# A change to a kernel

A Trainium2 kernel in Tile for eight cores. Each change is traced through the code before it is run; then its result is given, and at the end why.

## The inputs

From the reference program:

~~~python
D_MODEL = 1024
BATCH = 1
SEQ = 128
DEPTH = 1
DEC_BATCH = 1
DEC_SEQ = 512
PAST_LEN = 256
GRID_W = 64
POS_BASE = 10000.0
EPS = 1e-6
HG_HEADS = 4
HG_DK = 128
HG_DV = 128
HG_WIDTH = HG_HEADS * HG_DV
HG_CHUNK = 16
SG_GROUPS = 4
SG_WIDTH = 512
SG_GROUP_DIM = SG_WIDTH // SG_GROUPS
SG_CHUNK = 128
POOL_WINDOWS = (2, 4, 8, 16)
POOL_WIDTH = 512
POOL_GROUP_DIM = POOL_WIDTH // len(POOL_WINDOWS)
N_BRANCH = 3
IN_COLS = 5 * HG_WIDTH + 2 * SG_WIDTH + POOL_WIDTH + N_BRANCH * D_MODEL
D_FF = 2816
CONV_WIDTH = 3
N_MOD = 6
kernel_name = "hybrid_hgrn2_sgmlp_pool_diffusion_step"
_drawn_inputs = setup_float32
def setup_float32(seed: int = 0) -> dict:
    key = jax.random.key(0)
    ks = jax.random.split(key, 32)
    f32 = jnp.float32
    nrm = lambda k, shape, s: jax.random.normal(k, shape, f32) * s
    D = D_MODEL
    return {
        'x_prompt': nrm(ks[0], (BATCH, SEQ, D), 1.0),
        'x_sample': nrm(ks[1], (DEC_BATCH, DEC_SEQ, D), 1.0),
        'c': nrm(ks[2], (DEC_BATCH, D), 1.0),
        'state_hgrn': nrm(ks[3], (DEC_BATCH, DEPTH, 2, HG_HEADS, HG_DK, HG_DV), 0.5),
        'c_ctx': nrm(ks[4], (D,), 1.0),
        'norm_mix': 1.0 + nrm(ks[5], (DEPTH, D), 0.05),
        'norm_ffn': 1.0 + nrm(ks[6], (DEPTH, D), 0.05),
        'w_ada': nrm(ks[7], (DEPTH, D, N_MOD * D), 0.5 * D ** -0.5),
        'b_ada': nrm(ks[8], (DEPTH, N_MOD * D), 0.02),
        'w_in': nrm(ks[9], (DEPTH, D, IN_COLS), D ** -0.5),
        'lb_logits': nrm(ks[10], (DEPTH, 2, HG_WIDTH), 0.5),
        'hg_norm': 1.0 + nrm(ks[11], (DEPTH, HG_DV), 0.05),
        'w_branch_hg': nrm(ks[12], (DEPTH, HG_WIDTH, D), HG_WIDTH ** -0.5),
        'w_branch_sg': nrm(ks[13], (DEPTH, SG_WIDTH, D), SG_WIDTH ** -0.5),
        'w_branch_pool': nrm(ks[14], (DEPTH, POOL_WIDTH, D), POOL_WIDTH ** -0.5),
        'w_out': nrm(ks[15], (DEPTH, D, D), D ** -0.5),
        'sg_norm': 1.0 + nrm(ks[16], (DEPTH, SG_WIDTH), 0.05),
        'sg_w': nrm(ks[17], (DEPTH, SG_GROUPS, SG_CHUNK, SG_CHUNK), SG_CHUNK ** -0.5),
        'sg_b': 1.0 + nrm(ks[18], (DEPTH, SG_GROUPS, SG_CHUNK), 0.1),
        'pool_w': nrm(ks[19], (DEPTH, len(POOL_WINDOWS), POOL_GROUP_DIM, POOL_GROUP_DIM), POOL_GROUP_DIM ** -0.5),
        'pool_scale': 1.0 + nrm(ks[20], (DEPTH, POOL_WIDTH), 0.1),
        'ffn_up': nrm(ks[21], (DEPTH, D, 2 * D_FF), D ** -0.5),
        'ffn_conv_w': nrm(ks[22], (DEPTH, CONV_WIDTH, 2 * D_FF), CONV_WIDTH ** -0.5),
        'ffn_conv_b': nrm(ks[23], (DEPTH, 2 * D_FF), 0.02),
        'ffn_down': nrm(ks[24], (DEPTH, D_FF, D), D_FF ** -0.5),
        'final_norm': 1.0 + nrm(ks[25], (D,), 0.05),
    }
def setup_float32(seed=0):
    import zlib
    import numpy as np
    out = dict(_drawn_inputs(seed))
    spreads = {}
    factors = {'state_hgrn': 25.202,
     'norm_ffn': 4.078,
     'hg_norm': 8.0,
     'sg_norm': 8.0,
     'sg_b': 5.271,
     'pool_scale': 4.014,
     'ffn_conv_b': 8.0}
    for name, (base, spread) in spreads.items():
        noise = np.random.default_rng([zlib.crc32(name.encode()), seed]).standard_normal(out[name].shape)
        drawn = base * np.exp(spread * noise) if base else spread * noise
        out[name] = __import__('jax').numpy.asarray(drawn.astype(out[name].dtype))
    for name, factor in factors.items():
        out[name] = (out[name] * factor).astype(out[name].dtype)
    return out
def setup_inputs():
    return {k: jnp.asarray(v).astype(jnp.bfloat16) for k, v in setup_float32(0).items()}
~~~

## The kernel

This version passes the check below. Parts that the changes do not touch are left out, as marked.

~~~python
import numpy as np
import ml_dtypes
import concourse.bass as bass
from concourse import mybir
F32 = mybir.dt.float32
BF = mybir.dt.bfloat16
U16 = mybir.dt.uint16
I32 = mybir.dt.int32
AF = mybir.ActivationFunctionType
ALU = mybir.AluOpType
G8 = [list(range(8))]
D = 1024
EPS = 1e-6
NLEV = 7
def input_shard_spec():
    return {}
def _consts():
    bf = ml_dtypes.bfloat16
    t = np.arange(128)
    s_, t_ = np.meshgrid(t, t, indexing="ij")
    T = np.zeros((NLEV + 2, 128, 128), np.float32)
    M = np.zeros((6, 128, 32), np.uint16)
    for lv in range(NLEV):
        B = 128 >> lv
        m = (t_ // B) * B + B // 2 - 1
        right = (t_ % B) >= B // 2
        T[lv] = np.where(right, (s_ > m) & (s_ <= t_), (s_ > t_) & (s_ <= m))
    T[NLEV] = s_ <= t_
    T[NLEV + 1] = s_ > t_
    u, v = np.meshgrid(np.arange(32), np.arange(32), indexing="ij")
    for n, B in enumerate((32, 16, 8, 4, 2)):
        M[n] = np.tile((u // B == v // B) & (u % B < B // 2) & (v % B >= B // 2), (4, 1))
    M[5] = np.tile(u == v, (4, 1))
# ... lines 34 to 44 left out
        def full(n):
            a = np.zeros((n, n), np.float32)
            for q in range(n):
                lo, hi = max(q - w // 2, 0), min(q + w // 2, n)
                a[lo:hi, q] = 1.0 / (hi - lo)
                a[q, q] -= 1.0
            return a
# ... lines 52 to 62 left out
def kernel(tc, ins, outs):
# ... lines 64 to 67 left out
    c_id = nc.inline_tensor(np.eye(128).astype(ml_dtypes.bfloat16))
    sp = nc.sync.partition_id()
    vp = nc.vector.partition_id()
    toff = (nc.tensor.partition_id() % 2) * 256
    V, A, P, T = nc.vector, nc.scalar, nc.gpsimd, nc.tensor
    NT, NM = (NLEV + 2) * 128, 6 * 32
    SET6 = "natural_log_exp_and_others"
    def dep(a, b, sync=False):
        tc.add_manual_dep(a.ins, b.ins.name, mybir.DependencyInfo(
            mybir.DependencyClass.Sync if sync else mybir.DependencyClass.NoSync, mybir.DependencyReason.DATA),
            reason="order")
    last = {}
    def load(out, in_, after=None, eng=None):
        eng = eng or nc.sync
        i = eng.dma_start(out=out, in_=in_)
        if id(eng) in last:
            dep(i, last[id(eng)])
        last[id(eng)] = i
        if after is not None:
            dep(i, after, True)
        return i
    import contextlib
    st = contextlib.ExitStack()
    with st:
# ... lines 92 to 98 left out
        xo = p0.tile([80, D], BF, name="xo")
        pos_t = p0.tile([80, D], BF, name="pos_t")
        rowsA = cp.tile([16, 128], BF, name="rowsA")
        idt = cp.tile([128, 128], BF, name="idt")
        load(xo[0:64, :], ins["x_sample"][0].rearrange("(j r i) d -> r j i d", j=4, r=8)[
            bass.ds(sp, 1), :, :, :].rearrange("a j i d -> (a j) i d"))
        load(xo[64:80, :], ins["x_prompt"][0][bass.ds(sp * 16, 16), :])
        load(pos_t[:], c_pos[bass.ds(sp, 1), :, :].rearrange("a p f -> p (a f)"))
        load(rowsA[0:8, :], ins["c_ctx"].rearrange("(a b) -> a b", b=128), eng=nc.scalar)
        load(rowsA[8:16, :], ins["c"][0].rearrange("(a b) -> a b", b=128), eng=nc.scalar)
        load(idt[:], c_id[:, :], eng=nc.scalar)
        pre6 = A.preload_act_table_set(SET6)
        dep(pre6, last[id(nc.scalar)])
        wada_v = ins["w_ada"][0].rearrange("(k p) c -> p k c", p=128)
        wadaA = wp.tile([128, 8, 256], BF, name="wadaA")
        load(wadaA[:], wada_v[:, :, bass.ds(sp * 256, 256)])
        badaA = cp.tile([1, 256], BF, name="badaA")
        load(badaA[:], ins["b_ada"][:, bass.ds(sp * 256, 256)])
        rows = cp.tile([64, 128], BF, name="rows")
        RO = {}
# ... lines 119 to 125 left out
        NR = r0
        win = ins["w_in"][0].rearrange("(k p) c -> p k c", p=128)
        wf = wp.tile([128, 8, 128], BF, name="wf")
        wq = wp.tile([128, 8, 128], BF, name="wq")
        wi = wp.tile([128, 8, 320], BF, name="wi")
        wg = wp.tile([128, 8, 512], BF, name="wg")
        hs = sp // 2
        ds_ = sp % 2
        load(wf[:], win[:, :, bass.ds(hs * 128 + ds_ * 512 + 512, 128)])
        CA = cp.tile([128, NT + NM + 128 + 768], U16, name="CA")
        Tt = CA[:, 0:NT].bitcast(BF).rearrange("p (l f) -> p l f", f=128)
        Mt = CA[:, NT:NT + NM].rearrange("p (l f) -> p l f", f=32)
        causal = CA[:, NT + NM:NT + NM + 128].bitcast(BF)
        bandt = CA[:, NT + NM + 128:].bitcast(BF).rearrange("p (l f) -> p l f", f=128)
        load(wq[:], win[:, :, bass.ds(hs * 128, 128)])
        load(wi[:, :, 0:128], win[:, :, bass.ds(hs * 128 + 1536, 128)])
        ones = cp.tile([128, 128], BF, name="ones")
        V.memset(ones[:], 1.0)
        eps = cp.tile([128, 1], F32, name="eps")
        V.memset(eps[:], EPS)
        def gather(src, dst, pat="R p f -> S p R f"):
            with tc.collective(replica_groups=G8, shared_outs=[dst], sems=1) as cc:
                inc = cc.remote_dma_broadcast_einops(dst, src, remote_sem=cc.sems[0], repeat=pat)
                cc.wait_inc(cc.sems[0], inc, acquire=[dst])
        def a2a(src, dst, pat="R p S f -> S p R f"):
            with tc.collective(replica_groups=G8, shared_outs=[dst], sems=1) as cc:
                inc = cc.remote_dma_broadcast_einops(dst, src, remote_sem=cc.sems[0], rearrange=pat)
                cc.wait_inc(cc.sems[0], inc, acquire=[dst])
        def bc(ap, n):
            return ap.unsqueeze(2).to_broadcast([ap.shape[0], ap.shape[1], n])
        vec = cp.tile([128, 64], F32, name="vec")
        hT_own = None
        xT = wk.tile([128, 8, 80], F32, name="xT")
        hT = wk.tile([128, 8, 640], BF, name="hT", tag="hT")
        cw = cp.tile([128, 6, 4], F32, name="cw")
        wsT = cp.tile([128, 128], BF, name="wsT")
        bcol = cp.tile([128, 1], F32, name="bcol")
        modA = wk.tile([128, 2, 8, 2], F32, name="modA")
        modB = wk.tile([128, 4, 8, 2], F32, name="modB")
        sc = wk.tile([128, 8, 2], BF, name="sc")
        A1 = wk.tile([128, 8, 2], F32, name="A1")
        xf = wk.tile([80, D], BF, name="xf")
        xgr = [p0.tile([128, 8, 328 - 8 * h], BF, name=f"xg{h}") for h in range(2)]
        xgs = [t[:, :, 0:320].rearrange("p r (k t) -> p r k t", k=4) for t in xgr]
        xhTs = [wk.tile([128, 328 - 8 * h], BF, name=f"xhT{h}") for h in range(2)]
        with tc.psum_pool(name="ps0", bufs=1) as ps0:
            pr = ps0.tile([128, 16], BF, name="pr")
            T.transpose(pr[:], rowsA[:], idt[:16, :16])
            vc = wk.tile([128, 16], F32, name="vc")
            ivc = V.tensor_copy(vc[:], pr[:])
            ec = wk.tile([128, 16], F32, name="ec")
# ... lines 177 to 185 left out
            sq = p0.tile([80, D], BF, name="sq")
            ss = wk.tile([80, 1], F32, name="ss")
# ... lines 188 to 191 left out
            xh = p0.tile([80, D], BF, name="xh")
            pm = ps0.tile([128, 2, 2], F32, name="pm")
            for m in range(2):
                for k in range(8):
                    T.matmul(pm[:, m, :], lhsT=wadaA[:, k, m * 128:m * 128 + 128], rhs=sc[:, k, :], start=k == 0, stop=False)
                T.matmul(pm[:, m, :], lhsT=badaA[:, m * 128:m * 128 + 128], rhs=ones[0:1, 0:2], start=False, stop=True)
            pmf = pm[:].rearrange("p m s -> p (m s)")
            V.tensor_copy(xhTs[0][:, 320:324], pmf)
            V.tensor_tensor(xhTs[0][:, 324:328], pmf, xhTs[0][:, 320:324], op=ALU.subtract)
            for h in range(2):
                V.tensor_scalar(xh[:, h * 512:h * 512 + 512], xf[:, h * 512:h * 512 + 512], ss[:], None, op0=ALU.mult)
                px = ps0.tile([128, 4, 80], BF, name=f"px{h}")
                for k in range(4):
                    ipx = T.transpose(px[:, k, :], xh[:, (h * 4 + k) * 128:(h * 4 + k + 1) * 128], idt[:80, :80])
                ixh = V.tensor_copy(xhTs[h][:, 0:320], px[:].rearrange("p k t -> p (k t)"))
                gather(xhTs[h][:], xgr[h][:])
            pv = ps0.tile([128, 64], BF, name="pv")
            i_ = T.transpose(pv[:, :NR], rows[:NR, :], idt[:NR, :NR])
            dep(i_, ipx)
            wt0 = ps0.tile([128, 512], F32, name="wt0")
            for _ in range(7):
                i_ = T.matmul(wt0[:], lhsT=idt[:], rhs=wadaA[:].rearrange("p a c -> p (a c)")[:, bass.ds(toff, 512)], start=True, stop=True)
                dep(i_, ipx)
            prev = i_
            ivec = V.tensor_copy(vec[:, :NR], pv[:, :NR])
# ... lines 217 to 220 left out
            for k in range(8):
# ... lines 222 to 226 left out
                A.activation(hT[:, k, 512:640].rearrange("p (r i) -> p r i", r=8), xg[:, :, k % 4, 64:80],
                             AF.Identity, scale=A1[:, k, 0:1], bias=modA[:, 0, k, 0:1])
            load(CA[:, 0:NT + NM + 128], c_all[bass.ds(sp, 1), :, 0:NT + NM + 128].rearrange("a p f -> p (a f)"), after=mods_i[1])
            for k_, off in enumerate((2560, 3072, 3584)):
                load(wi[:, :, 128 + 64 * k_:192 + 64 * k_], win[:, :, bass.ds(sp * 64 + off, 64)])
            s0 = cp.tile([128, 128], BF, name="s0")
            load(s0[:], ins["state_hgrn"].rearrange("b l e h k v -> (b l e h) k v")[
                bass.ds(ds_ * 4 + hs, 1), :, :].rearrange("a k v -> k (a v)"))
            load(CA[:, NT + NM + 128:], c_all[bass.ds(sp, 1), :, NT + NM + 128:].rearrange("a p f -> p (a f)"))
            load(wg[:, :, 384:512], win[:, :, bass.ds(hs * 128 + 2048, 128)])
            for gi in (2, 0, 1):
                load(wg[:, :, gi * 128:gi * 128 + 128], win[:, :, bass.ds(sp * 128 + 4096 + gi * 1024, 128)])
            wadaB = wp.tile([128, 8, 512], BF, name="wadaB")
            sgw = cp.tile([128, 128], BF, name="sgw")
            load(sgw[:], ins["sg_w"][0][bass.ds(hs, 1), :, :].rearrange("a t s -> t (a s)"))
            rows2 = cp.tile([1, 128], BF, name="rows2")
            load(rows2[:], ins["sg_b"][0][bass.ds(hs, 1), :])
            vgain = cp.tile([128, 64], BF, name="vgain")
            load(vgain[:], ins["sg_norm"][0][bass.ds(sp * 64, 64)].partition_broadcast(128))
            crows = cp.tile([4, 704], BF, name="crows")
            cwv = ins["ffn_conv_w"][0].rearrange("w (a c) -> w a c", a=2)
            load(crows[0:3, :].rearrange("w (a c) -> w a c", a=2), cwv[:, :, bass.ds(sp * 352, 352)])
            load(crows[3:4, :].rearrange("w (a c) -> w a c", a=2),
                 ins["ffn_conv_b"].rearrange("w (a c) -> w a c", a=2)[:, :, bass.ds(sp * 352, 352)])
        sq_st.close()
        s2 = contextlib.ExitStack()
        p2 = s2.enter_context(tc.sbuf_pool(name="p2", bufs=1, reuse_waits="tile"))
        o_snd = wk.tile([128, 8, 80], BF, name="o_snd")
        o_rcv = wk.tile([128, 8, 80], BF, name="o_rcv")
        sg_snd = wk.tile([64, 8, 80], BF, name="sg_snd")
        sg_rcv = wk.tile([64, 8, 80], BF, name="sg_rcv")
        pz_snd = wk.tile([128, 8, 128], BF, name="pz_snd")
        pz_rcv = wk.tile([128, 8, 128], BF, name="pz_rcv")
        P.memset(pz_snd[64:128, :, 48:128], 0.0)
        g_snd = wk.tile([128, 3, 8, 80], BF, name="g_snd")
        thg = wk.tile([128, 3, 8, 80], BF, name="thg")
        hgate = wk.tile([128, 4, 80], F32, name="hgate")
        merged = wk.tile([128, 8, 80], BF, name="merged")
        A2 = wk.tile([128, 8, 2], F32, name="A2")
        wsg = wb.tile([64, 8, D], BF, name="wsg")
        wpl = wb.tile([64, 8, 128], BF, name="wpl")
        wbp = wb.tile([128, 4, D], BF, name="wbp")
        wbh = wb.tile([128, 4, D], BF, name="wbh")
        wo = wb.tile([128, 8, D], BF, name="wo")
        wu = wp.tile([128, 8, 2, 352], BF, name="wu")
        wd = wp.tile([128, 3, D], BF, name="wd")
        with tc.psum_pool(name="psX", bufs=1) as psX, tc.psum_pool(name="psB", bufs=2) as psB:
            zf = psX.tile([128, 5, 128], F32, name="zf", tag="x")
            zqs = psB.tile([128, 512], F32, name="zqs", tag="w")
            zqp = psB.tile([128, 128], F32, name="zqp", tag="w")
            for h in range(2):
# ... lines 278 to 282 left out
                for k in range(h * 4, h * 4 + 4):
                    for j in range(5):
                        i_ = T.matmul(zf[:, j, :], lhsT=hT[:, k, j * 128:j * 128 + 128], rhs=wf[:, k, :],
                                      start=k == 0 and j in (0, 4), stop=k == 7 and j in (3, 4))
                        dep(i_, prev)
                        prev = i_
            eq = p2.tile([128, 640], F32, name="eq")
# ... lines 290 to 292 left out
            e = p2.tile([128, 5, 128], F32, name="e")
# ... lines 294 to 297 left out
            L = p2.tile([128, 5, 128], F32, name="L")
            A.activation(L[:], e[:], AF.Ln, bias=1.0)
            Lb = p2.tile([128, 5, 128], BF, name="Lb")
            iLb = V.tensor_copy(Lb[:], L[:])
            f = p2.tile([128, 5, 128], F32, name="f")
            A.activation(f[:], L[:], AF.Exp, scale=-1.0)
            ktok = p2.tile([128, 5, 128], BF, name="ktok")
            V.tensor_tensor(ktok[:], e[:], f[:], op=ALU.mult)
            A.activation(eq[:], eq[:], AF.Exp, scale=-1.0)
            PM = p2.tile([128, 2, 640], BF, name="PM")
            q1 = vp % 2
            def slot(e_, lo, hi):
                return PM[:, bass.ds(e_, 1), lo:hi].rearrange("p a t -> p (a t)")
            for src, lo, hi in ((zqs, 0, 512), (zqp, 512, 640)):
                V.scalar_tensor_tensor(slot(1 - q1, lo, hi), src[:], float(128 ** -0.5), eq[:, lo:hi], op0=ALU.mult, op1=ALU.mult)
            pk = psB.tile([128, 5, 128], BF, name="pk", tag="w")
            for j in range(5):
                T.transpose(pk[:, j, :], ktok[:, j, :], idt[:])
            V.tensor_copy(slot(q1, 0, 640), pk[:].rearrange("p j t -> p (j t)"))
            Eall = p2.tile([128, NLEV + 1, 640], BF, name="Eall")
            Ev = []
            for l0, l1 in ((0, 4), (4, 8)):
                Dp = psB.tile([128, 4, 128], F32, name="Dp", tag="d")
                for lv in range(l0, l1):
                    if lv < NLEV:
                        T.matmul(Dp[:, lv - l0, :], lhsT=Lb[:, 4, :], rhs=Tt[:, lv, :], start=True, stop=True)
                    else:
                        T.matmul(Dp[:, lv - l0, :], lhsT=Tt[:, NLEV + 1, :], rhs=Lb[:, 4, :], start=True, stop=True)
                A.activation(Eall[:, l0:l1, 512:640], Dp[:], AF.Exp, scale=-1.0)
            Wc = p2.tile([128, 5, 32], BF, name="Wc")
            V.memset(Wc[:], 0.0)
            def blocks(dst, g0, g1):
                for j in range(5):
                    for b in range(4):
                        c0 = j * 128 + b * 32
                        T.matmul(dst[b * 32:b * 32 + 32, j, :], lhsT=g0[:, c0:c0 + 32], rhs=g1[:, c0:c0 + 32], start=True, stop=True)
            X = psX.tile([128, 5, 128], F32, name="X", tag="x")
            for lv in range(NLEV):
                B = 128 >> lv
                Dp = psB.tile([128, 4, 128], F32, name="Dp", tag="d")
                for j in range(4):
                    T.matmul(Dp[:, j, :], lhsT=Lb[:, j, :], rhs=Tt[:, lv, :], start=True, stop=True)
                E = Eall[:, lv, :]
# ... lines 341 to 346 left out
                if lv < 2:
                    for j in range(5):
                        for o in range(0, 128, B):
                            c0 = j * 128 + o
                            T.matmul(X[o:o + B, j, o:o + B], lhsT=Gt[:, c0:c0 + B], rhs=Gt[:, c0:c0 + B], start=True, stop=True)
                else:
                    W = psB.tile([128, 5, 32], F32, name="W", tag="w")
                    blocks(W, Gt, Gt)
                    V.copy_predicated(Wc[:], Mt[:, lv - 2, :].unsqueeze(1).to_broadcast([128, 5, 32]), W[:])
                if lv == 1:
                    Dp = psB.tile([128, 4, 128], F32, name="Dp", tag="d")
                    for j in range(4):
                        T.matmul(Dp[:, j, :], lhsT=Tt[:, NLEV + 1, :], rhs=Lb[:, j, :], start=True, stop=True)
                    kend = p2.tile([128, 5, 128], BF, name="kend")
                    A.activation(Eall[:, NLEV, 0:512], Dp[:].rearrange("p j t -> p (j t)"), AF.Exp, scale=-1.0)
                    V.tensor_tensor(kend[:].rearrange("p j t -> p (j t)"), Eall[:, NLEV, :], ktok[:].rearrange("p j t -> p (j t)"), op=ALU.mult)
                    pdc = psB.tile([128, 5, 2], F32, name="pdc", tag="w")
                    for j in range(5):
                        T.matmul(pdc[:, j, :], lhsT=Lb[:, j, :], rhs=ones[:, 0:2], start=True, stop=True)
                    dec = p2.tile([128, 10], F32, name="dec")
                    A.activation(dec[:], pdc[:].rearrange("p j s -> p (j s)"), AF.Exp, scale=-1.0)
                if lv == 4:
                    Dp = psB.tile([128, 4, 128], F32, name="Dp", tag="d")
                    for j in range(4):
                        T.matmul(Dp[:, j, :], lhsT=Lb[:, j, :], rhs=Tt[:, NLEV, :], start=True, stop=True)
                    qpre = p2.tile([128, 4, 128], BF, name="qpre")
                    A.activation(qpre[:], Dp[:], AF.Exp, scale=-1.0)
                    V.tensor_tensor(qpre[:].rearrange("p j t -> p (j t)"), qpre[:].rearrange("p j t -> p (j t)"), slot(1 - q1, 0, 512), op=ALU.mult)
                if lv == 2:
                    W = psB.tile([128, 5, 32], F32, name="W", tag="w")
                    blocks(W, PM[:, 0, :], PM[:, 1, :])
                    V.copy_predicated(Wc[:], Mt[:, 5, :].unsqueeze(1).to_broadcast([128, 5, 32]), W[:])
                    Ssb = p2.tile([128, 5, 128], BF, name="Ssb")
                    V.tensor_tensor(Ssb[:], X[:], causal.unsqueeze(1).to_broadcast([128, 5, 128]), op=ALU.mult)
            for b in range(4):
                V.tensor_copy(Ssb[b * 32:b * 32 + 32, :, b * 32:b * 32 + 32], Wc[b * 32:b * 32 + 32, :, :])
            load(wpl[:], ins["pool_w"][0].rearrange("g (a c) d -> c (g a) d", c=64), after=Ev[0])
            wov = ins["w_out"][0].rearrange("(r c) d -> c r d", c=128)
            wbpv = ins["w_branch_pool"][0].rearrange("(r c) d -> c r d", c=128)
            wbhv = ins["w_branch_hg"][0].rearrange("(r c) d -> c r d", c=128)
            wsgv = ins["w_branch_sg"][0].rearrange("(r c) d -> c r d", c=64)
            load(wbp[:], wbpv, after=Ev[0])
            load(wbh[:], wbhv, after=Ev[2])
            load(wsg[:, 0:4, :], wsgv[:, 0:4, :], after=Ev[4])
            load(wsg[:, 4:8, :], wsgv[:, 4:8, :], after=Ev[6])
            itok = p2.tile([128, 5, 128], BF, name="itok")
            ztok = p2.tile([128, 5, 192], BF, name="ztok")
            for j0, j1 in ((0, 4), (4, 5)):
                zi = psB.tile([128, 4, 128], F32, name="zi", tag="f")
# ... lines 396 to 399 left out
            for j0, j1 in ((0, 2), (2, 4), (4, 5)):
                zi = psB.tile([128, 2, 192], F32, name="zu", tag="f")
                for j in range(j0, j1):
                    for k in range(8):
                        T.matmul(zi[:, j - j0, :], lhsT=hT[:, k, j * 128:j * 128 + 128], rhs=wi[:, k, 128:320], start=k == 0, stop=k == 7)
                V.tensor_copy(ztok[:, j0:j1, :], zi[:, 0:j1 - j0, :])
            U = psB.tile([128, 4, 128], F32, name="U", tag="d")
            for j in range(4):
                T.matmul(U[:, j, :], lhsT=kend[:, j, :], rhs=itok[:, j, :], start=True, stop=True)
            Up = psB.tile([128, 128], F32, name="Up", tag="w")
            iU = T.matmul(Up[:], lhsT=kend[:, 4, :], rhs=itok[:, 4, :], start=True, stop=True)
            Sall = p2.tile([128, 4, 128], F32, name="Sall")
            tp = [q1 * 3, q1 + 1, 2 - q1, q1 * (-3) + 3]
            def dsl(t, e_):
                return t[:, bass.ds(e_, 1), :].rearrange("p a v -> p (a v)")
            i_ = V.tensor_copy(dsl(Sall, tp[0]), s0[:])
            dep(i_, iLb)
            for n in range(3):
                V.scalar_tensor_tensor(dsl(Sall, tp[n + 1]), dsl(Sall, tp[n]), dec[:, bass.ds(tp[n] * 2, 1)], dsl(U, tp[n]),
                                       op0=ALU.mult, op1=ALU.add)
            Sb = p2.tile([128, 4, 128], BF, name="Sb")
            V.tensor_copy(Sb[:], Sall[:])
            oT = psX.tile([128, 5, 128], F32, name="oT", tag="x")
            for j in range(5):
                T.matmul(oT[:, j, :], lhsT=itok[:, j, :], rhs=Ssb[:, j, :], start=True, stop=j == 4)
                if j < 4:
                    T.matmul(oT[:, j, :], lhsT=Sb[:, j, :], rhs=qpre[:, j, :], start=False, stop=True)
            iosnd = V.tensor_copy(o_snd[:].rearrange("p r (j i) -> p j r i", j=5), oT[:].rearrange("p j (r i) -> p j r i", r=8))
            sfin = wk.tile([128, 128], BF, name="sfin")
            V.tensor_copy(sfin[:], Up[:])
            uv = p2.tile([128, 5, 128], BF, name="uv")
            i0 = A.activation(uv[:], ztok[:, :, 0:128], AF.Gelu_apprx_tanh)
            dep(i0, Ev[-1])
            iuv = i0
            vsq = p2.tile([128, 5, 64], F32, name="vsq")
            V.tensor_tensor(vsq[:], uv[:, :, 64:128], uv[:, :, 64:128], op=ALU.mult)
            vss = p2.tile([128, 5], F32, name="vss")
            ivss = V.tensor_reduce(vss[:], vsq[:], axis=mybir.AxisListType.X, op=ALU.add)
            vssa = p2.tile([128, 8, 5], F32, name="vssa")
            gather(vss[:], vssa[:])
            a2a(o_snd[:], o_rcv[:])
            pws = psB.tile([128, 128], BF, name="pws", tag="w")
            T.transpose(pws[:], sgw[:], idt[:])
            V.tensor_copy(wsT[:], pws[:])
            pb = psB.tile([128, 2], F32, name="pb", tag="w")
            T.matmul(pb[:], lhsT=rows2[:], rhs=ones[0:1, 0:2], start=True, stop=True)
            V.tensor_copy(bcol[:], pb[:, 0:1])
            ppl = psX.tile([64, 5, 128], F32, name="ppl", tag="x")
            for j in range(5):
                terms = [(j, 5)] if j == 4 else [(j, 0 if j == 0 else 2 if j == 3 else 1)]
                if 0 < j < 4:
                    terms.append((j - 1, 3))
                if j < 3:
                    terms.append((j + 1, 4))
                for n_, (sj, bi) in enumerate(terms):
                    T.matmul(ppl[:, j, :], lhsT=ztok[:, sj, 128:192], rhs=bandt[:, bi, :], start=n_ == 0, stop=n_ == len(terms) - 1)
            ippz = V.tensor_copy(pz_snd[0:64, :, 48:128].rearrange("p r (j i) -> p j r i", j=5), ppl[:].rearrange("p j (r i) -> p j r i", r=8))
            px2 = psB.tile([128, 8, 80], BF, name="px2", tag="w")
            for k in range(8):
                i_ = T.transpose(px2[:, k, :], xf[:, k * 128:(k + 1) * 128], idt[:80, :80])
                dep(i_, iU)
            i_ = A.activation(xT[:], px2[:], AF.Copy)
            dep(i_, iuv)
            sp_o = {}
            zg_ = psB.tile([128, 384], F32, name="zg_", tag="f")
            for k in range(8):
                lw = wg[:, k, 384:512]
                T.matmul(zg_[:, 0:256], lhsT=lw, rhs=hT[:, k, bass.ds(toff, 256)], start=k == 0, stop=False)
                T.matmul(zg_[:, 256:384], lhsT=lw, rhs=hT[:, k, 512:640], start=False, stop=k == 7)
            tg = p2.tile([128, 384], F32, name="tg")
            izg = A.activation(tg[:], zg_[:], AF.Tanh, scale=0.5)
            dep(izg, iuv)
            for j in range(3):
                ipz = V.scalar_tensor_tensor(pz_snd[:, :, j * 16:j * 16 + 16], tg[:, j * 128:j * 128 + 128].rearrange("p (r i) -> p r i", r=8), 1.0,
                                             zg_[:, j * 128:j * 128 + 128].rearrange("p (r i) -> p r i", r=8), op0=ALU.add, op1=ALU.mult)
            a2a(pz_snd[:], pz_rcv[:])
            osum = wk.tile([128, 4, 80], F32, name="osum")
            ov = o_rcv[:].rearrange("p (h e) t -> p h e t", e=2)
            iosum = V.tensor_tensor(osum[:], ov[:, :, 0, :], ov[:, :, 1, :], op=ALU.add)
            osq = p2.tile([128, 4, 80], BF, name="osq")
            iosq = V.tensor_tensor(osq[:], osum[:], osum[:], op=ALU.mult)
            def spatial():
                vr = p2.tile([128, 5], F32, name="vr")
                sp_o["vr"] = V.tensor_reduce(vr[:], vssa[:].rearrange("p r j -> p j r"), axis=mybir.AxisListType.X, op=ALU.add)
                va = p2.tile([128, 5], F32, name="va")
                vb = p2.tile([128, 5], F32, name="vb")
                V.tensor_scalar(vr[:], vr[:], 1.0 / 512, EPS, op0=ALU.mult, op1=ALU.add)
                V.tensor_scalar(va[:].bitcast(I32), vr[:].bitcast(I32), 1, None, op0=ALU.arith_shift_right)
                V.tensor_scalar(va[:].bitcast(I32), va[:].bitcast(I32), -1, 0x5F3759DF, op0=ALU.mult, op1=ALU.add)
                for _ in range(2):
                    V.tensor_tensor(vb[:], va[:], va[:], op=ALU.mult)
                    V.scalar_tensor_tensor(vb[:], vb[:], -0.5, vr[:], op0=ALU.mult, op1=ALU.mult)
                    sp_o["nw"] = V.scalar_tensor_tensor(va[:], vb[:], 1.5, va[:], op0=ALU.add, op1=ALU.mult)
                vr = va
                vn = p2.tile([128, 5, 64], BF, name="vn")
                for j in range(5):
                    i_ = V.scalar_tensor_tensor(vn[:, j, :], uv[:, j, 64:128], vr[:, j:j + 1], vgain[:], op0=ALU.mult, op1=ALU.mult)
                    dep(i_, iosq)
                pmx = psB.tile([128, 320], F32, name="pmx", tag="w")
                sp_o["pmx"] = T.matmul(pmx[:], lhsT=wsT[:], rhs=vn[:].rearrange("p j c -> p (j c)"), start=True, stop=True)
                osg = p2.tile([128, 5, 64], BF, name="osg")
                V.scalar_tensor_tensor(osg[:], pmx[:].rearrange("p (j c) -> p j c", j=5), bcol[:], uv[:, :, 0:64], op0=ALU.add, op1=ALU.mult)
                psg = psB.tile([64, 5, 128], BF, name="psg", tag="w")
                for j in range(5):
                    sp_o["psg"] = T.transpose(psg[:, j, :], osg[:, j, :], idt[:])
                sp_o["sg"] = V.tensor_copy(sg_snd[:].rearrange("p r (j i) -> p j r i", j=5), psg[:].rearrange("p j (r i) -> p j r i", r=8))
            spatial()
            pss = psB.tile([128, 320], F32, name="pss", tag="w")
            ipss = T.matmul(pss[:], lhsT=ones[:], rhs=osq[:].rearrange("p h t -> p (h t)"), start=True, stop=True)
            ors = wk.tile([128, 320], F32, name="ors")
            hgh = wk.tile([128, 1], F32, name="hgh")
            V.tensor_scalar(hgh[:], vec[:, RO["hgn"]:RO["hgn"] + 1], 0.5, None, op0=ALU.mult)
            zr = pz_rcv[:].rearrange("p (h e) t -> p h e t", e=2)
            hg_ = hgh[:]
            og = wk.tile([128, 4, 80], F32, name="og")
            for a, b, c_ in ((0, 32, zr[:, :, 0, 0:32]), (32, 64, zr[:, :, 1, 0:32]), (64, 80, zr[:, :, 0, 32:48])):
                V.scalar_tensor_tensor(og[:, :, a:b], c_, hg_, osum[:, :, a:b], op0=ALU.mult, op1=ALU.mult)
            pp1 = psB.tile([128, 4, 80], F32, name="pp1", tag="w")
            for g in range(4):
                for a in range(2):
                    ipp = T.matmul(pp1[:, g, :], lhsT=wpl[:, 2 * g + a, :], rhs=pz_rcv[0:64, 2 * g + a, 48:128], start=a == 0, stop=a == 1)
            pool_o = wk.tile([128, 4, 80], BF, name="pool_o")
            ipool = V.tensor_tensor(pool_o[:], pp1[:], bc(vec[:, RO["psc"]:RO["psc"] + 4], 80), op=ALU.mult)
            gsig = []
            for n_, m in enumerate((2, 0, 1)):
                zs = psB.tile([128, 512], F32, name="zs", tag="d")
                zp = psB.tile([128, 128], F32, name="zp", tag="f")
                for k in range(8):
                    lw = wg[:, k, m * 128:(m + 1) * 128]
                    i_ = T.matmul(zs[:], lhsT=lw, rhs=hT[:, k, 0:512], start=k == 0, stop=k == 7)
                    if n_ == 2 and k == 0:
                        dep(i_, ipss)
                    if n_ == 2 and k == 4:
                        dep(i_, sp_o["pmx"])
                    T.matmul(zp[:], lhsT=lw, rhs=hT[:, k, 512:640], start=k == 0, stop=k == 7)
                gsig.append(A.activation(g_snd[:, m, :, 0:64].rearrange("p r (j i) -> p j r i", j=4),
                                         zs[:].rearrange("p (j r i) -> p j r i", j=4, r=8), AF.Tanh, scale=0.5))
                gsig.append(A.activation(g_snd[:, m, :, 64:80], zp[:].rearrange("p (r i) -> p r i", r=8), AF.Tanh, scale=0.5))
                if n_ == 2:
                    a2a(sg_snd[:], sg_rcv[:])
                a2a(g_snd[:, m], thg[:, m])
            pre6 = A.preload_act_table_set(SET6)
            for i_ in gsig:
                dep(pre6, i_)
            i_ = A.activation(ors[:], pss[:], AF.Ln, scale=1.0 / 128, bias=eps[:])
            dep(i_, pre6)
            iors = A.activation(ors[:], ors[:], AF.Exp, scale=-0.5)
            on = wk.tile([128, 4, 80], BF, name="on")
            ion = V.tensor_tensor(on[:].rearrange("p h t -> p (h t)"), og[:].rearrange("p h t -> p (h t)"), ors[:], op=ALU.mult)
            badaB = cp.tile([1, 512], BF, name="badaB")
            load(badaB[:], ins["b_ada"][:, bass.ds(sp * 512 + 2048, 512)])
            for q in range(2):
                load(wadaB[:, q * 4:q * 4 + 4, :], wada_v[:, q * 4:q * 4 + 4, bass.ds(sp * 512 + 2048, 512)], after=(iuv, iosnd)[q])
            for q in range(4):
                load(wo[:, :, q * 256:q * 256 + 256], wov[:, :, q * 256:q * 256 + 256], after=(sp_o["nw"], gsig[3], sp_o["sg"], ion)[q])
        s2.close()
        s3 = contextlib.ExitStack()
        p3 = s3.enter_context(tc.sbuf_pool(name="p3", bufs=1, reuse_waits="tile"))
        CH = ((0, 48), (48, 80))
        x1c = [wk.tile([128, 8, hi - lo], F32, name=f"x1{n}") for n, (lo, hi) in enumerate(((0, 49), (48, 80)))]
        h2c = [wk.tile([128, 8, hi - lo], BF, name=f"h2o{n}") for n, (lo, hi) in enumerate(((0, 49), (48, 80)))]
        h2g = [wk.tile([128, 8, 8, hi - lo], BF, name=f"h2g{n}") for n, (lo, hi) in enumerate(((0, 49), (48, 80)))]
        with tc.psum_pool(name="psC", bufs=2) as psC:
            macc = p3.tile([128, 2, 320], BF, name="macc")
            pe_b = [None]
            def branch(gi, kt, lhs, rhs):
                pb_ = psC.tile([128, 2, 512], F32, name="pb_", tag="big", bufs=3)
                for b in range(2):
                    for m in range(4):
                        for k in range(kt):
                            M_ = b * 4 + m
                            pe_b[0] = T.matmul(pb_[:, b, m * 80:(m + 1) * 80], lhsT=lhs(k, M_), rhs=rhs(k), start=k == 0, stop=k == kt - 1)
                th = thg[:, gi].rearrange("p (b m) t -> p b (m t)", b=2)
                return pb_[:, :, 0:320], th
            pmB = psC.tile([128, 4, 2], F32, name="pmB", tag="s")
            for m in range(4):
                for k in range(8):
                    T.matmul(pmB[:, m, :], lhsT=wadaB[:, k, m * 128:m * 128 + 128], rhs=sc[:, k, :], start=k == 0, stop=False)
                ipm = T.matmul(pmB[:, m, :], lhsT=badaB[:, m * 128:m * 128 + 128], rhs=ones[0:1, 0:2], start=False, stop=True)
            modB_own = wk.tile([128, 8], F32, name="modB_own")
            V.tensor_copy(modB_own[:], pmB[:].rearrange("p m s -> p (m s)"))
            gather(modB_own[:], modB[:].rearrange("p t (r f) s -> p (t r) (f s)", r=2))
            mt = p3.tile([128, 2, 320], BF, name="mt")
            pbp, th = branch(2, 4, lambda k, m: wbp[:, k, m * 128:(m + 1) * 128], lambda k: pool_o[:, k, :])
            paces = [V.scalar_tensor_tensor(macc[:], th, 1.0, pbp, op0=ALU.add, op1=ALU.mult)]
            pbh, th = branch(0, 4, lambda k, m: wbh[:, k, m * 128:(m + 1) * 128], lambda k: on[:, k, :])
            paces.append(V.scalar_tensor_tensor(mt[:], th, 1.0, pbh, op0=ALU.add, op1=ALU.mult))
            V.tensor_tensor(macc[:], macc[:], mt[:], op=ALU.add)
            pbs, th = branch(1, 8, lambda k, m: wsg[:, k, m * 128:(m + 1) * 128], lambda k: sg_rcv[:, k, :])
            paces.append(V.scalar_tensor_tensor(mt[:], th, 1.0, pbs, op0=ALU.add, op1=ALU.mult))
            imrg = V.tensor_tensor(merged[:].rearrange("p (b m) t -> p b (m t)", b=2), macc[:], mt[:], op=ALU.add)
            wuv = ins["ffn_up"][0].rearrange("(k p) (a c) -> p k a c", p=128, a=2)
            for q in range(2):
                for a in range(2):
                    load(wu[:, q * 4:q * 4 + 4, a, :], wuv[:, q * 4:q * 4 + 4, a, bass.ds(sp * 352, 352)], after=(paces[0], paces[1], paces[1], imrg)[2 * q + a])
            V.tensor_scalar(modB[:, 0], modB[:, 0], 0.5, None, op0=ALU.mult)
            V.scalar_tensor_tensor(A2[:], modB[:, 2], 1.0, bc(vec[:, RO["nffn"]:RO["nffn"] + 8], 2), op0=ALU.add, op1=ALU.mult)
            pc = psC.tile([128, 6, 4], BF, name="pc", tag="s")
            for a in range(2):
                for m in range(3):
                    w = 128 if m < 2 else 96
                    i_ = T.transpose(pc[:w, a * 3 + m, :], crows[:, a * 352 + m * 128:a * 352 + m * 128 + w], idt[:4, :4])
                    dep(i_, pe_b[0])
            for a in range(2):
# ... lines 604 to 606 left out
            po = [psC.tile([128, 4, 80], F32, name=f"po{b}", tag="s") for b in range(2)]
            for M_ in range(8):
                for k in range(8):
                    T.matmul(po[M_ // 4][:, M_ % 4, :], lhsT=wo[:, k, M_ * 128:(M_ + 1) * 128],
                             rhs=merged[:, k, :], start=k == 0, stop=k == 7)
            for n, (lo, hi) in enumerate(((0, 49), (48, 80))):
                x1, h2o, w = x1c[n], h2c[n], hi - lo
                parts = [(lo, min(hi, 64), 1)] + ([(64, hi, 0)] if hi > 64 else [])
                sq_ = p3.tile([128, 8, w], BF, name=f"sqa{n}")
                xn = p3.tile([128, 8, w], F32, name=f"xn{n}")
# ... lines 617 to 627 left out
                p_ = psC.tile([128, w], F32, name=f"pa{n}", tag="big", bufs=3)
                for k in range(8):
                    laststat = T.matmul(p_[:], lhsT=ones[:], rhs=sq_[:, k, :], start=k == 0, stop=k == 7)
                r_ = p3.tile([128, w], F32, name=f"ra{n}")
                i_ = A.activation(r_[:], p_[:], AF.Ln, scale=1.0 / D, bias=eps[:])
# ... lines 633 to 638 left out
        sall = wk.tile([128, 8, 128], BF, name="sall")
# ... lines 640 to 643 left out
        UW = (385, 258)
        h2n = [lt.tile([128, 8, UW[n]], BF, name=f"h2n{n}") for n in range(2)]
# ... lines 646 to 659 left out
        acts = [[lt.tile([128, (384, 257)[n]], BF, name=f"act{n}{m}") for m in range(3)] for n in range(2)]
        y_snd = [lt.tile([128, 8, 8, hi - lo], BF, name=f"ysnd{n}") for n, (lo, hi) in enumerate(CH)]
        y_rcv = [lt.tile([128, 8, 8, hi - lo], BF, name=f"yrcv{n}") for n, (lo, hi) in enumerate(CH)]
        fos = [lt.tile([hi - lo, D], BF, name=f"fo{n}") for n, (lo, hi) in enumerate(CH)]
        falls = [lt.tile([hi - lo, 8, D], BF, name=f"fall{n}") for n, (lo, hi) in enumerate(CH)]
        with tc.psum_pool(name="psD", bufs=2) as psD, tc.psum_pool(name="psE", bufs=1) as psE:
            def up(n):
                for m in range(3):
                    w = 128 if m < 2 else 96
                    cvs = []
                    for a in range(2):
                        U = psD.tile([128, UW[n]], F32, name="U", tag=f"u{a}")
                        for k in range(8):
                            lw = wu[:, k, a, m * 128:m * 128 + w]
                            if n == 0 and m == 0 and a == 0:
                                ga = h2g[0][:, :, k, :]
                                i_ = T.matmul(U[:w, 0:384].rearrange("p (j r i) -> p j r i", j=3, r=8), lhsT=lw,
# ... lines 677 to 682 left out
                        L_ = (384, 257)[n]
                        ci = a * 3 + m
                        cv = lt.tile([128, L_], F32, name=f"cv{a}{n}", bufs=2)
                        cb = lt.tile([128, L_], BF if a else F32, name=f"cb{a}{n}", bufs=2)
# ... lines 687 to 695 left out
                    sl = lt.tile([128, (384, 257)[n]], BF, name=f"sl{n}", bufs=2)
# ... lines 697 to 699 left out
            def down(n, m0, m1):
                for M_ in range(m0, m1):
                    y = psD.tile([128, 384], F32, name="y", tag="y" if n == 0 else ("y", "u0", "u1")[M_ % 3], **({"bufs": 3} if n == 0 or M_ % 3 == 0 else {}))
# ... lines 703 to 721 left out
            def total(n):
                lo, hi = CH[n]
                w = hi - lo
                y2 = psE.tile([128, 8, w], F32, name=f"y2{n}", tag="y2")
                for r in range(8):
                    pe_last[n] = T.matmul(y2[:].rearrange("p m t -> p (m t)"), lhsT=idt[:], rhs=y_rcv[n][:, r].rearrange("p m t -> p (m t)"),
                             start=r == 0, stop=r == 7)
                return y2
            def final(n, y2):
                lo, hi = CH[n]
                w = hi - lo
                x2 = lt.tile([128, 8, w], F32, name=f"x2{n}")
                V.tensor_tensor(x2[:], y2[:], x1c[n][:, :, 0:w], op=ALU.add)
                xb2 = lt.tile([128, 8, w], BF, name=f"xb2{n}")
                V.tensor_tensor(xb2[:], x2[:], bc(vec[:, RO["fin"]:RO["fin"] + 8], w), op=ALU.mult)
                sq_ = lt.tile([128, 8, w], BF, name=f"sqf{n}")
                A.activation(sq_[:], x2[:], AF.Square)
                p_ = psD.tile([w, 1], F32, name=f"pq{n}", tag="y", bufs=3)
                for k in range(8):
                    ipq = T.matmul(p_[:], lhsT=sq_[:, k, :], rhs=ones[:, 0:1], start=k == 0, stop=k == 7)
                pf = psE.tile([w, D], BF, name=f"pf{n}", tag="y2")
# ... lines 743 to 745 left out
                r3 = lt.tile([w, 1], F32, name=f"r3{n}")
# ... lines 747 to 759 left out
            wtile = psE.tile([128, 512], F32, name="wtile", tag="y2")
# ... lines 761 to 780 left out
~~~

## The check

Each version is built for the chip and then run in the instruction-level simulator with its race detector on. The run must end, and the outputs must be finite and agree with the reference within bounds. A version can fail by a data race, a semaphore race, a deadlock, NaN or inf, wrong values, a read of memory that it has not written, or a refusal by the build. The simulator fills memory that was never written with NaN and refuses most reads of bytes that still belong to an earlier tile. Tile gives a tile its slot at its first write; tiles of one tag take their slots in the order in which the code first writes them, while other ready work may be reordered; a deadlock over slots is found when the kernel is built.

## Change 1, to the kernel above

~~~diff
--- before.py
+++ after.py
@@ -68,7 +68,8 @@
     c_id = nc.inline_tensor(np.eye(128).astype(ml_dtypes.bfloat16))
     sp = nc.sync.partition_id()
     vp = nc.vector.partition_id()
-    toff = (nc.tensor.partition_id() % 2) * 256
+    tpid = nc.tensor.partition_id()
+    toff = (tpid % 2) * 256
     V, A, P, T = nc.vector, nc.scalar, nc.gpsimd, nc.tensor
     NT, NM = (NLEV + 2) * 128, 6 * 32
     SET6 = "natural_log_exp_and_others"
@@ -170,6 +171,8 @@
         xhTs = [wk.tile([128, 328 - 8 * h], BF, name=f"xhT{h}") for h in range(2)]
         with tc.psum_pool(name="ps0", bufs=1) as ps0:
             pr = ps0.tile([128, 16], BF, name="pr")
+            wt0 = ps0.tile([128, 512], F32, name="wt0")
+            T.matmul(wt0[:, 0:64], lhsT=ones[:], rhs=ones[:, bass.ds(tpid % 2 * 64, 64)], start=True, stop=True)
             T.transpose(pr[:], rowsA[:], idt[:16, :16])
             vc = wk.tile([128, 16], F32, name="vc")
             ivc = V.tensor_copy(vc[:], pr[:])
@@ -208,9 +211,8 @@
             pv = ps0.tile([128, 64], BF, name="pv")
             i_ = T.transpose(pv[:, :NR], rows[:NR, :], idt[:NR, :NR])
             dep(i_, ipx)
-            wt0 = ps0.tile([128, 512], F32, name="wt0")
             for _ in range(7):
-                i_ = T.matmul(wt0[:], lhsT=idt[:], rhs=wadaA[:].rearrange("p a c -> p (a c)")[:, bass.ds(toff, 512)], start=True, stop=True)
+                i_ = T.matmul(wt0[:], lhsT=idt[:], rhs=wadaA[:, 0:2, :].rearrange("p a c -> p (a c)"), start=True, stop=True)
                 dep(i_, ipx)
             prev = i_
             ivec = V.tensor_copy(vec[:, :NR], pv[:, :NR])
@@ -452,7 +454,7 @@
                 if j < 3:
                     terms.append((j + 1, 4))
                 for n_, (sj, bi) in enumerate(terms):
-                    T.matmul(ppl[:, j, :], lhsT=ztok[:, sj, 128:192], rhs=bandt[:, bi, :], start=n_ == 0, stop=n_ == len(terms) - 1)
+                    ippl = T.matmul(ppl[:, j, :], lhsT=ztok[:, sj, 128:192], rhs=bandt[:, bi, :], start=n_ == 0, stop=n_ == len(terms) - 1)
             ippz = V.tensor_copy(pz_snd[0:64, :, 48:128].rearrange("p r (j i) -> p j r i", j=5), ppl[:].rearrange("p j (r i) -> p j r i", r=8))
             px2 = psB.tile([128, 8, 80], BF, name="px2", tag="w")
             for k in range(8):
@@ -501,10 +503,11 @@
                 V.scalar_tensor_tensor(osg[:], pmx[:].rearrange("p (j c) -> p j c", j=5), bcol[:], uv[:, :, 0:64], op0=ALU.add, op1=ALU.mult)
                 psg = psB.tile([64, 5, 128], BF, name="psg", tag="w")
                 for j in range(5):
-                    sp_o["psg"] = T.transpose(psg[:, j, :], osg[:, j, :], idt[:])
+                    i_ = sp_o["psg"] = T.transpose(psg[:, j, :], osg[:, j, :], idt[:])
+                    sp_o.setdefault("psg0", i_)
                 sp_o["sg"] = V.tensor_copy(sg_snd[:].rearrange("p r (j i) -> p j r i", j=5), psg[:].rearrange("p j (r i) -> p j r i", r=8))
             spatial()
-            pss = psB.tile([128, 320], F32, name="pss", tag="w")
+            pss = psX.tile([128, 320], F32, name="pss", tag="x")
             ipss = T.matmul(pss[:], lhsT=ones[:], rhs=osq[:].rearrange("p h t -> p (h t)"), start=True, stop=True)
             ors = wk.tile([128, 320], F32, name="ors")
             hgh = wk.tile([128, 1], F32, name="hgh")
@@ -517,19 +520,21 @@
             pp1 = psB.tile([128, 4, 80], F32, name="pp1", tag="w")
             for g in range(4):
                 for a in range(2):
-                    ipp = T.matmul(pp1[:, g, :], lhsT=wpl[:, 2 * g + a, :], rhs=pz_rcv[0:64, 2 * g + a, 48:128], start=a == 0, stop=a == 1)
+                    i_ = ipp = T.matmul(pp1[:, g, :], lhsT=wpl[:, 2 * g + a, :], rhs=pz_rcv[0:64, 2 * g + a, 48:128], start=a == 0, stop=a == 1)
+                    sp_o.setdefault("pp0", i_)
             pool_o = wk.tile([128, 4, 80], BF, name="pool_o")
             ipool = V.tensor_tensor(pool_o[:], pp1[:], bc(vec[:, RO["psc"]:RO["psc"] + 4], 80), op=ALU.mult)
-            gsig = []
+            gsig, g3 = [], {}
             for n_, m in enumerate((2, 0, 1)):
                 zs = psB.tile([128, 512], F32, name="zs", tag="d")
                 zp = psB.tile([128, 128], F32, name="zp", tag="f")
                 for k in range(8):
                     lw = wg[:, k, m * 128:(m + 1) * 128]
                     i_ = T.matmul(zs[:], lhsT=lw, rhs=hT[:, k, 0:512], start=k == 0, stop=k == 7)
-                    if n_ == 2 and k == 0:
+                    g3[k] = i_
+                    if n_ == 2 and k == 2:
                         dep(i_, ipss)
-                    if n_ == 2 and k == 4:
+                    if n_ == 2 and k == 5:
                         dep(i_, sp_o["pmx"])
                     T.matmul(zp[:], lhsT=lw, rhs=hT[:, k, 512:640], start=k == 0, stop=k == 7)
                 gsig.append(A.activation(g_snd[:, m, :, 0:64].rearrange("p r (j i) -> p j r i", j=4),
@@ -538,6 +543,10 @@
                 if n_ == 2:
                     a2a(sg_snd[:], sg_rcv[:])
                 a2a(g_snd[:, m], thg[:, m])
+            dep(ipss, g3[1])
+            dep(sp_o["pmx"], g3[4])
+            dep(sp_o["psg0"], g3[7])
+            dep(sp_o["pp0"], sp_o["psg"])
             pre6 = A.preload_act_table_set(SET6)
             for i_ in gsig:
                 dep(pre6, i_)
@@ -549,9 +558,9 @@
             badaB = cp.tile([1, 512], BF, name="badaB")
             load(badaB[:], ins["b_ada"][:, bass.ds(sp * 512 + 2048, 512)])
             for q in range(2):
-                load(wadaB[:, q * 4:q * 4 + 4, :], wada_v[:, q * 4:q * 4 + 4, bass.ds(sp * 512 + 2048, 512)], after=(iuv, iosnd)[q])
+                load(wadaB[:, q * 4:q * 4 + 4, :], wada_v[:, q * 4:q * 4 + 4, bass.ds(sp * 512 + 2048, 512)], after=(iuv, ippl)[q])
             for q in range(4):
-                load(wo[:, :, q * 256:q * 256 + 256], wov[:, :, q * 256:q * 256 + 256], after=(sp_o["nw"], gsig[3], sp_o["sg"], ion)[q])
+                load(wo[:, :, q * 256:q * 256 + 256], wov[:, :, q * 256:q * 256 + 256], after=(sp_o["pmx"], gsig[5], ion, ion)[q])
         s2.close()
         s3 = contextlib.ExitStack()
         p3 = s3.enter_context(tc.sbuf_pool(name="p3", bufs=1, reuse_waits="tile"))
@@ -591,7 +600,7 @@
             wuv = ins["ffn_up"][0].rearrange("(k p) (a c) -> p k a c", p=128, a=2)
             for q in range(2):
                 for a in range(2):
-                    load(wu[:, q * 4:q * 4 + 4, a, :], wuv[:, q * 4:q * 4 + 4, a, bass.ds(sp * 352, 352)], after=(paces[0], paces[1], paces[1], imrg)[2 * q + a])
+                    load(wu[:, q * 4:q * 4 + 4, a, :], wuv[:, q * 4:q * 4 + 4, a, bass.ds(sp * 352, 352)], after=(paces[1], paces[1], paces[2], paces[2])[2 * q + a])
             V.tensor_scalar(modB[:, 0], modB[:, 0], 0.5, None, op0=ALU.mult)
             V.scalar_tensor_tensor(A2[:], modB[:, 2], 1.0, bc(vec[:, RO["nffn"]:RO["nffn"] + 8], 2), op0=ALU.add, op1=ALU.mult)
             pc = psC.tile([128, 6, 4], BF, name="pc", tag="s")
~~~

### Trace

1. The hunks in order.
- a) `tpid` names the tensor engine's partition id; `toff` has the same value as before.
- b) `wt0` (pool `ps0`) is allocated beside `pr`, and a matmul over `ones` writes `wt0[:, 0:64]`.
- c) The old allocation goes. The seven warm-up matmuls read `wadaA[:, 0:2, :]` statically.
- d) `ippl` names the pooling matmuls.
- e) `psg0` keeps the first transpose of `osg`. `pss` moves from `psB` tag "w" to `psX` tag "x".
- f) `pp0` keeps the first pool-weight matmul.
- g) `g3[k]` keeps the `zs` matmuls. The `ipss` edge moves from k 0 to 2, and the `pmx` edge from k 4 to 5.
- h) Four edges are added: `ipss` after `g3[1]`, `pmx` after `g3[4]`, `psg0` after `g3[7]`, `pp0` after the last `psg`.
- i) The `after=` anchors of the `wadaB`, `wo` and `wu` loads change.

2. Early matmul (b). `lhsT=ones[:]` is [128,128] bf16. `rhs=ones[:, bass.ds(tpid % 2 * 64, 64)]` parses as `(tpid % 2) * 64`, so it starts at 0 or 64 and ends at 64 or 128, inside `ones`. The output is 128 x 64 fp32, 256 bytes of one bank. Who writes `ones` first? `V.memset(ones[:], 1.0)` stands before the pool, under the same name, and Tile draws that read-after-write. K = 128 and M = 128 agree, and both operands are in SBUF. Closed.

3. `wt0` in `ps0`. Does the move cost a bank? The pool has `bufs=1` and the tag is the variable name; one allocation is replaced by one, at 2048 bytes, so the pool's total is unchanged. Only the time of the first write moves. The early write and the seven later ones are all from TensorE with `start=True, stop=True`. The Trainium skill's PSUM page says TensorE's PSUM writes land in issue order, and each `first_mm` overwrites, so no sum leaks. No printed line reads `wt0`.

4. Warm-up operand (c). `wadaA` is [128,8,256], so `wadaA[:, 0:2, :]` flattens to 512 contiguous columns, one full bank of fp32 output. `load(wadaA[:], ...)` fills it all. `toff` still serves `hT[:, k, bass.ds(toff, 256)]`, whose largest end is 512 of 640. Closed.

5. Space for `pss` in "x". Tag "x" holds `zf`, `X`, `oT`, `ppl`, each 5*128*4 = 2560 bytes, hence two banks. `pss` is 320*4 = 1280 bytes and fits in the first. `psB` has three tags, each two slots of one bank: 6 + 2 = 8 banks, as before.

6. Can `pss` get its slot? The order in "x" is `zf, X, oT, ppl, pss`. `pss` waits for the release of `ppl`, whose only printed reader is `ippz`, a copy into `pz_snd`. That copy needs only the `ppl` matmuls, which need `ztok` and `bandt`, so nothing later is required. `pss` itself is read by the `AF.Ln` into `ors`, inside the `psX` block, and no later tile of "x" follows it. No circle here.

7. Order in "w" now: `pws, pb, px2, pmx, psg, pp1`, two slots. `pmx` waits for `pb`, read into `bcol`. `psg` waits for `px2`, read into `xT`. `pp1` waits for `pmx`, read into `osg`. Earlier `pss` sat between `psg` and `pp1`. The new edge `dep(sp_o["pp0"], sp_o["psg"])` asks that `pp1` come after the `psg` transposes, which themselves come after `osg`, so it agrees with the slot order.

8. Do the reversed edges close a cycle? They point from instructions traced earlier to ones traced later, so this deserves the full chain. For n_ = 2, m = 1:
- k = 0, 1: `g3[0]`, `g3[1]` need the third `zs` slot.
- then `ipss` (after `g3[1]`), then `g3[2]` (after `ipss`).
- `g3[3]`, `g3[4]`, then `pmx`, then `g3[5]`.
- `g3[6]`, `g3[7]`, then `psg0` to the last `psg`, then `pp0`.

The dictionary `g3` is overwritten in each of the three trips, so at the `dep` lines it holds the last trip's matmuls. The `if n_ == 2` edges are on the same trip. The order is a straight line.

9. Does the third `zs` need anything behind that line? Tag "d" runs `U, zs0, zs1, zs2`; `zs2` needs `zs0` released by `gsig[0]`. Tag "f" runs `zg_, zp0, zp1, zp2`; `zp1` needs `zg_` released by the `ipz` operations and `izg`, and `zp2` needs `gsig[1]`. The `gsig` Tanh activations read `zs` and `zp` and write fresh slices of `g_snd`. None needs `pss`, `pmx`, `psg` or `pp1`. `zs0` and `zs1` carry no new edge.

10. Inputs of the inserted matmuls. `ipss` needs `osq`, from `osum`, from `a2a(o_snd, o_rcv)`, traced long before. `pmx` needs `vn`, with `vssa` gathered earlier and `dep(i_, iosq)`. Neither waits on a collective traced after the gates. `a2a(sg_snd, sg_rcv)` now starts after `g3[7]` and precedes `a2a(g_snd[:, 1])`. Even if collectives are served in traced order, the former needs only `psg`, and the first two gate exchanges precede it. `pp0` needs `pz_rcv`, earlier again. Closed, with every core running the same order.

11. Accumulation with matmuls put in between. While `zs2` is open with k 0..7, `ipss` starts in the "x" bank and `pmx` in a "w" bank. Each `first_mm` clears bits of its own bank only, by the PSUM page of the Trainium skill, and live tiles never share a bank. The sums of `zs2` and `zp2` survive.

12. Load anchors. All these loads sit in one chained sync queue: `badaB`, `wadaB` 0 (`iuv`), `wadaB` 1 (`ippl`), `wo` 0..3 (`pmx`, `gsig[5]`, `ion`, `ion`), then `wu` (`paces[1]`, `paces[1]`, `paces[2]`, `paces[2]`). `ippl` is bound by the loop, its last value at j = 4. `gsig` has six entries, so index 5 exists. Does an anchor need a load queued behind it? `pmx` needs `sgw` and `vgain`, loaded earlier. `ion` needs `og` and `ors`, thus `pss` and `pre6`, no late load. `paces[1]` needs `wbh` and `on`; `paces[2]` needs `wsg` and `sg_rcv`; all are queued before. `paces` has three entries by then. `pmB`, possibly ahead of the branches on TensorE, needs only `wadaB` and `badaB`, which lie before the `wo` waits. No hang on the queue.

13. Correctness of moving anchors. They only delay or advance writes into `wadaB`, `wo`, `wu`. The readers (`pmB`, `po`, `up`) are ordered by Tile's own tracking of the tile. Any slot inherited from another tile waits on that tile's release, not on the hand-written anchor.

14. `psC` after `psX`. `pb_` and `pmB` wait for the users of `psX`, the `ors` Ln among them. That activation waits on `pre6`, hence on the six `gsig`, none of which needs `psC`. Closed.

15. Weighing. Nothing printed fails. What stays open is whether the builder accepts an edge to an instruction traced later; the Trainium skill does not say. The riskiest new access is `pss` in the single slot of "x", written between `g3[1]` and `g3[2]`; `ippz`, which frees `ppl` without any later work, closes it. The forecast is that the version passes.

Verdict before the run: it passes the check (chance of passing: 85 in 100).

### Result

The version passed the check.

## Why change 1 passed

A near version deadlocked:

~~~text
concourse.bass_interp.DeadlockException: Deadlock detected!
Core 0, ins I-857, InstMatmult from kernel.py::501 deadlocked waiting for instruction I-945, InstMatmult from kernel.py::533 to start in instruction I-857
Core 0, ins I-859, InstTensorScalarPtr from kernel.py::503 deadlocked waiting for instruction I-857, InstMatmult from kernel.py::501 to complete in instruction I-859
Core 0, ins I-861, InstMatmult from kernel.py::506 deadlocked waiting for instruction I-859, InstTensorScalarPtr from kernel.py::503 to complete in instruction I-861
[cut]
~~~

From that version to this one:

~~~diff
--- before.py
+++ after.py
@@ -508,5 +508,5 @@
                 sp_o["sg"] = V.tensor_copy(sg_snd[:].rearrange("p r (j i) -> p j r i", j=5), psg[:].rearrange("p j (r i) -> p j r i", r=8))
             spatial()
-            pss = psB.tile([128, 320], F32, name="pss", tag="w")
+            pss = psX.tile([128, 320], F32, name="pss", tag="x")
             ipss = T.matmul(pss[:], lhsT=ones[:], rhs=osq[:].rearrange("p h t -> p (h t)"), start=True, stop=True)
             ors = wk.tile([128, 320], F32, name="ors")
~~~

The weak place is the group of edges written after the gate loop: `dep(ipss, g3[1])`, `dep(sp_o["pmx"], g3[4])`, `dep(sp_o["psg0"], g3[7])`. With the `if n_ == 2` edges on `g3[2]` and `g3[5]`, they make `pss` and then `pmx` be written between matmuls of the third gate, and `psg` after its last `zs` matmul. Tiles of one tag must also be first written in code order.

In the near version `pss` was the next "w" tile after `pmx` and `psg`, with two slots. `pss` must then be first written after `psg`, whose transposes need `osg`, and the `osg` operation reads `pmx`. But `dep(i_, ipss)` stands on `g3[2]`, and `pmx` waits for `g3[4]`, which follows `g3[2]`. That is a circle: `pss`, `g3[2]`, `g3[4]`, `pmx`, `osg`, `psg`, `pss`.

The message shows part of it, and the line numbers in the hunk headers name the instructions: I-857 (line 501), the `pmx` matmul, waits for the `zs` matmul I-945 (line 533) to start; I-859 (line 503), the `osg` operation, waits for I-857; I-861 (line 506), a `psg` transpose, waits for I-859. The cut hides the link back to `pss`.

`pss = psX.tile([128, 320], F32, name="pss", tag="x")` breaks the circle. Its predecessor in "x" is `ppl`, released by `ippz`, which needs nothing from the third gate. The rule, code order of first writes within a tag, comes from the stated check; the edges come from the code.

On a chip. No chip run of this version is shown, and a pass in the simulator leaves that open.

The trace in hindsight. Step 6 decided it, with steps 7 and 8: `ppl` is freed by `ippz`, "w" runs `pws, pb, px2, pmx, psg, pp1`, and the added edges form a line. Recounted: "x" tiles are 2560 bytes, `pss` 1280, banks 6 + 2 = 8. Step 7 noted that `pss` formerly sat between `psg` and `pp1` but did not draw the circle that this would have made.

The pass settles step 15's doubt for this build: edges to instructions traced later are accepted. The near version's message, in which I-857 waits for the later-traced I-945, shows that such an edge is enforced. Steps 10 and 12 leaned partly on producers in left-out lines, such as those of `itok`; the pass bears them out in the simulator only.

To carry over. When hand-written edges place a tile's first write ahead of the first writes of other tiles, check that its pool tag's code order asks for the same order. If the tag would make it wait for a first write that lies behind its own successors, the edges and the tag's order form a circle.
